# A change to a kernel

A Trainium2 kernel in Tile for eight cores. Each change is traced through the code before it is run; then its result is given, and at the end why.

## The inputs

From the reference program:

~~~python
D_MODEL = 1024
BATCH = 1
SEQ = 512
DEPTH = 2
GRID_W = 64
CTX_LEN = 256
HEAD_DIM = 64
BLOCK = 128
EPS = 1e-6
ROPE_THETA = 10000.0
NEG_INF = -1e30
A_HEADS = 4
A_KV_HEADS = 2
WINDOW = 128
B_HEADS = 4
B_Q_RANK = 192
B_KV_RANK = 128
B_NOPE = 64
B_ROPE = 32
B_V = 64
C_HEADS = 4
C_QK = 32
C_V = 64
D_HEADS = 4
D_KV_HEADS = 2
N_EXPERTS = 16
CAPACITY_FACTOR = 2
D_EXPERT = 1024
A_COLS = A_HEADS * HEAD_DIM + 2 * A_KV_HEADS * HEAD_DIM
B_COLS = B_Q_RANK + B_KV_RANK + B_ROPE
C_COLS = 4 * C_HEADS * C_QK + C_HEADS * C_V
D_COLS = D_HEADS * HEAD_DIM + 2 * D_KV_HEADS * HEAD_DIM
IN_COLS = A_COLS + B_COLS + C_COLS + D_COLS
COL_SPLITS = (A_COLS, A_COLS + B_COLS, A_COLS + B_COLS + C_COLS)
MIX_WIDTH = A_HEADS * HEAD_DIM + B_HEADS * B_V + C_HEADS * C_V + D_HEADS * HEAD_DIM
kernel_name = "hybrid_parallel_heads_diffusion_block"
_drawn_inputs = setup_float32
def setup_float32(seed: int = 0) -> dict:
    key = jax.random.key(0)
    ks = jax.random.split(key, 24)
    D, L = D_MODEL, DEPTH
    def nrm(i, shape, s):
        return jax.random.normal(ks[i], shape, jnp.float32) * s
    def gain(i, shape):
        return 1.0 + nrm(i, shape, 0.02)
    return {
        "x": nrm(0, (BATCH, SEQ, D), 1.0),
        "c": nrm(1, (BATCH, D), 1.0),
        "ctx": nrm(2, (BATCH, CTX_LEN, D), 1.0),
        "c_ctx": nrm(3, (D,), 1.0),
        "w_mod": nrm(4, (L, D, 6 * D), 0.5 * D ** -0.5),
        "b_mod": nrm(5, (L, 6 * D), 0.02),
        "g_attn": gain(6, (L, D)),
        "g_ffn": gain(7, (L, D)),
        "w_in": nrm(8, (L, D, IN_COLS), D ** -0.5),
        "a_sink": nrm(9, (L, A_HEADS), 0.5),
        "b_q_norm": gain(10, (L, B_Q_RANK)),
        "b_w_uq": nrm(11, (L, B_Q_RANK, B_HEADS * (B_NOPE + B_ROPE)), B_Q_RANK ** -0.5),
        "b_kv_norm": gain(12, (L, B_KV_RANK)),
        "b_w_ukv": nrm(13, (L, B_KV_RANK, B_HEADS * (B_NOPE + B_V)), B_KV_RANK ** -0.5),
        "c_lambda": nrm(14, (L, 4, C_QK), 0.1),
        "c_subln": gain(15, (L, C_V)),
        "d_q_norm": gain(16, (L, HEAD_DIM)),
        "d_k_norm": gain(17, (L, HEAD_DIM)),
        "w_out": nrm(18, (L, MIX_WIDTH, D), MIX_WIDTH ** -0.5),
        "w_router": nrm(19, (L, D, N_EXPERTS), D ** -0.5),
        "w_gate": nrm(20, (L, N_EXPERTS, D, D_EXPERT), D ** -0.5),
        "w_up": nrm(21, (L, N_EXPERTS, D, D_EXPERT), D ** -0.5),
        "w_down": nrm(22, (L, N_EXPERTS, D_EXPERT, D), D_EXPERT ** -0.5),
        "g_final": gain(23, (D,)),
    }
def setup_float32(seed=0):
    import zlib
    import numpy as np
    out = dict(_drawn_inputs(seed))
    spreads = {}
    factors = {'g_attn': 8.0,
     'g_ffn': 5.832,
     'a_sink': 8.0,
     'b_q_norm': 8.0,
     'b_w_uq': 2.691,
     'b_kv_norm': 8.0,
     'c_lambda': 2.997,
     'c_subln': 8.0,
     'd_q_norm': 8.0,
     'd_k_norm': 8.0,
     'g_final': 2.905}
    for name, (base, spread) in spreads.items():
        noise = np.random.default_rng([zlib.crc32(name.encode()), seed]).standard_normal(out[name].shape)
        drawn = base * np.exp(spread * noise) if base else spread * noise
        out[name] = __import__('jax').numpy.asarray(drawn.astype(out[name].dtype))
    for name, factor in factors.items():
        out[name] = (out[name] * factor).astype(out[name].dtype)
    return out
def setup_inputs():
    return {k: jnp.asarray(v).astype(jnp.bfloat16) for k, v in setup_float32(0).items()}
~~~

## The kernel

This version passes the check below. Parts that the changes do not touch are left out, as marked.

~~~python
import math
import ml_dtypes
import numpy as np
import concourse.bass as bass
from concourse import mybir
C8 = ("core_a", "core_b", "hbm")
G8 = [list(range(8))]
BF, F16, F32 = mybir.dt.bfloat16, mybir.dt.float16, mybir.dt.float32
ALU, ACTF, AX = mybir.AluOpType, mybir.ActivationFunctionType, mybir.AxisListType
P, D, T, NLAT, NCTX = 128, 1024, 96, 64, 32
EPS = 1e-6
DEPTH = 2
CHUNKS_COL = (0, 1, 3, 4)
NKB = 13
NVH = 12
VW = 129
def input_shard_spec():
    return {
        "x": (None, C8, None),
        "ctx": (None, C8, None),
        "c": (None, C8),
        "c_ctx": (C8,),
        "w_mod": (None, C8, None),
        "w_gate": (None, C8, None, None),
        "w_up": (None, C8, None, None),
        "w_down": (None, C8, None, None),
    }
# ... lines 28 to 60 left out
def kernel(tc, ins, outs):
    nc = tc.nc
    V, S, PE, PL, SY = nc.vector, nc.scalar, nc.tensor, nc.gpsimd, nc.sync
    def bc(ap, shape, *axes):
        for a in axes:
            ap = ap.unsqueeze(a)
        return ap.to_broadcast(shape)
# ... lines 68 to 76 left out
    iota_np = np.tile(np.arange(64, dtype=np.float32)[None] - 1000.0, (P, 1))
    iota_d = nc.inline_tensor(iota_np, name="iotam")
    def pool(name, bufs=1, **kw):
        return tc.tile_pool(name=name, bufs=bufs, **kw)
    with pool("const") as cst, pool("wslot", 5) as wsl, pool("wfix") as wfx, pool("small", 2) as sm:
        psum = {}
        class Banks:
            def __init__(self, name, pairs, singles, proj=0):
                self.cm = pool(name, space=bass.MemoryType.PSUM)
                self.n = (pairs, singles, proj)
            def __enter__(self):
                psum["p"], psum["n"] = self.cm.__enter__(), self.n
            def __exit__(self, *a):
                self.cm.__exit__(*a)
        def big():
            return psum["p"].tile([P, 1024], F32, name="big", tag="big", bufs=psum["n"][0])
        def one(shape=None, dt=F32):
            return psum["p"].tile(shape or [P, 512], dt, name="one", tag="one", bufs=psum["n"][1])
        def pjt():
            return psum["p"].tile([P, 512], F32, name="pj", tag="pj", bufs=psum["n"][2])
        def gate(dst, ev):
            PL.tensor_copy(dst, ev)
        pid = SY.partition_id()
        ccb = cst.tile([P, 2], BF, name="ccb")
        SY.dma_start(out=ccb[:, 0:1], in_=ins["c"][:, :].rearrange("a p -> p a"))
        SY.dma_start(out=ccb[:, 1:2], in_=ins["c_ctx"][:].unsqueeze(1))
        wm = [wsl.tile([P, 8192], BF, name="wslot") for _ in range(2)]
        xin = wm[0][0:T, 6144:7168]
        SY.dma_start(out=xin[0:64, :], in_=ins["x"][0])
        SY.dma_start(out=xin[64:96, :], in_=ins["ctx"][0])
        SY.dma_start(out=wm[0][:, 0:2048], in_=ins["w_mod"][0, :, 0:2048])
        c16 = cst.tile([P, 3 * P], BF, name="c16")
        SY.dma_start(out=c16[:], in_=cst16_d[:, :])
        identb, trib, onesb = c16[:, 0:P], c16[:, P:2 * P], c16[:, 2 * P:3 * P]
        id32 = cst.tile([P, P], F32, name="id32")
        SY.dma_start(out=id32[:], in_=id32_d[:, :])
        rows = cst.tile([P, P], BF, name="rows")
# ... lines 114 to 116 left out
        rows2 = cst.tile([8, P], BF, name="rows2")
        def win_src(l):
            return ins["w_in"][l].rearrange("(k p) c -> p k c", p=P)
        def load_bd(l):
            wbc = wfx.tile([P, 8, 1120], BF, name="wbc")
            return [wbc, None]
        def load_ad():
            return wsl.tile([P, 8, 1024], BF, name="wslot")
        def dma_b(w, l):
            SY.dma_start(out=w[0][:, :, 0:352], in_=win_src(l)[:, :, 512:864])
        def dma_d(w, l):
            SY.dma_start(out=w[1][:, :, 512:1024], in_=win_src(l)[:, :, 1632:2144])
        def dma_a(w, l):
            SY.dma_start(out=w[1][:, :, 0:512], in_=win_src(l)[:, :, 0:512])
        def dma_c(w, l):
            SY.dma_start(out=w[0][:, :, 352:864], in_=win_src(l)[:, :, 864:1376])
            SY.dma_start(out=w[0][:, :, 864:1120], in_=win_src(l)[:, :, 1376:1632])
        def load_b(l):
            uq = wfx.tile([P, 2, 384], BF, name="uq")
            SY.dma_start(out=uq[:, 0, :], in_=ins["b_w_uq"][l, 0:128])
            SY.dma_start(out=uq[0:64, 1, :], in_=ins["b_w_uq"][l, 128:192])
            ukv = wfx.tile([P, 512], BF, name="ukv")
            SY.dma_start(out=ukv[:], in_=ins["b_w_ukv"][l])
            return uq, ukv
        def load_wout(l, ev=None):
            w = wfx.tile([P, 8, D], BF, name="wout")
            s = ins["w_out"][l].rearrange("(k p) c -> p k c", p=P)
            for q in range(4):
                if ev is not None:
                    gate(w[:, 2 * q, 0:1], ev)
                SY.dma_start(out=w[:, 2 * q:2 * q + 2, :], in_=s[:, 2 * q:2 * q + 2, :])
            return w
        def load_exp(l, i, ev=None):
            e, nm = divmod(i, 3)
            w = wsl.tile([P, 8, D], BF, name="wslot")
            s = ins[("w_gate", "w_up", "w_down")[nm]][l, e].rearrange("(k p) c -> p k c", p=P)
            for q in range(4):
                if ev is not None:
                    gate(w[:, 2 * q, 0:1], ev)
                SY.dma_start(out=w[:, 2 * q:2 * q + 2, :], in_=s[:, 2 * q:2 * q + 2, :])
            return w
        rope = cst.tile([T, 96], F32, name="rope")
        SY.dma_start(out=rope[:], in_=rope_d[bass.ds(pid * T, T), :])
        bn_b = cst.tile([T, 2, 320], BF, name="bn_b")
        SY.dma_start(out=bn_b[:, :, 0:192], in_=ins["b_q_norm"][:, :].partition_broadcast(T))
        SY.dma_start(out=bn_b[:, :, 192:320], in_=ins["b_kv_norm"][:, :].partition_broadcast(T))
        win = load_bd(0)
        win[1] = load_ad()
# ... lines 165 to 167 left out
        dn_b = cst.tile([T, 2, 2, 64], BF, name="dn_b")
# ... lines 169 to 171 left out
        ones32 = cst.tile([P, P], F32, name="ones32")
        V.memset(ones32[:], 1.0)
        mhalf = cst.tile([P, 8], F32, name="mhalf")
        V.memset(mhalf[:], -0.5)
        NS = (64, 32)
        qA = [cst.tile([P, 2, 4, n], F16, name="qA%d" % n) for n in NS]
        qD = [cst.tile([P, 2, 4, n], F16, name="qD%d" % n) for n in NS]
        qB = [cst.tile([P, 2, 4, n], F16, name="qB%d" % n) for n in NS]
        qC = [cst.tile([P, 2, 4, 2, n], F16, name="qC%d" % n) for n in NS]
        qR = [cst.tile([T, 4, n], F16, name="qR%d" % n) for n in NS]
        for q in qC:
            PL.memset(q[:], 0.0)
        cols = cst.tile([P, P], F32, name="cols")
        mods = cst.tile([P, 2, 48, 2], F32, name="mods")
        xT = cst.tile([P, 8, T], F32, name="xT")
        cc4 = cst.tile([P, 4], BF, name="cc4")
        ident16 = cst.tile([P, P], F16, name="ident16")
        dn, sub = dn_b, cst.tile([T, 2, 64], F32, name="sub")
        neglam = cst.tile([T, 2], F32, name="neglam")
        wr = cst.tile([P, 2, 8, 16], F32, name="wr")
        wrm = cst.tile([P, 2, 2, 8, 16], F32, name="wrm")
        rbias = cst.tile([T, 2, 16], F32, name="rbias")
        snk = cst.tile([P, 2, 3], F32, name="snk")
        nsnk = cst.tile([P, 2, 3], F32, name="nsnk")
        maskS = cst.tile([P, 512], BF, name="maskS")
        maskT = cst.tile([P, 512], BF, name="maskT")
        iotam = cst.tile([P, 64], F32, name="iotam")
        cols2 = cst.tile([P, 8], F32, name="cols2")
        lam_init = [0.8 - 0.6 * math.exp(-0.3 * l) for l in range(2)]
        def mod_mm(dst, jobs):
            pt = one()
            for n, (w, c0) in enumerate(jobs):
                PE.matmul(pt[:, 4 * n:4 * n + 4], lhsT=w[:, c0:c0 + 128], rhs=cc4[:], start=True, stop=True)
            V.tensor_reduce(dst, pt[:, 0:4 * len(jobs)].rearrange("p (n h c) -> p n c h", h=2, c=2), AX.X, ALU.add)
        def gains(l, which):
            sc = mods[:, l, 8 + 24 * which:16 + 24 * which, :]
            g = cols[:, 16 * which + 8 * l:16 * which + 8 * l + 8]
            V.scalar_tensor_tensor(sc, sc, 1.0, bc(g, [P, 8, 2], 2), ALU.add, ALU.mult)
        def allgather_mod(dst, mine):
            with tc.collective(replica_groups=G8, shared_outs=[dst[:]], sems=1) as cc:
                inc = cc.remote_dma_broadcast_einops(dst[:], mine[:].rearrange("p a b -> p (a b)"), remote_sem=cc.sems[0], repeat="R p f -> S p R f")
                cc.wait_inc(cc.sems[0], inc, acquire=[dst[:]])
        def late_small():
            rb = wm[1][:, 6144:6400].rearrange("p (l k e) -> p l k e", l=2, k=8)
            SY.dma_start(out=rb, in_=ins["w_router"][:, :, :].rearrange("l (k p) e -> p l k e", p=P))
            PL.tensor_copy(wr[:], rb)
            SY.dma_start(out=rows2[:], in_=ins["g_final"][:].rearrange("(a b) -> a b", b=P))
            SY.dma_start(out=maskS[:], in_=ms_d[bass.ds(pid * P, P), :])
            SY.dma_start(out=maskT[:], in_=mt_d[bass.ds(pid * P, P), :])
            SY.dma_start(out=iotam[:], in_=iota_d[:, :])
            sub_b = wm[1][0:T, 6656:6784].rearrange("p (a b) -> p a b", a=2)
            lam_b = wm[1][0:T, 6400:6656].rearrange("p (a b c) -> p a b c", a=2, b=4)
            snk_b = wm[1][:, 6784:6792]
            SY.dma_start(out=snk_b, in_=ins["a_sink"][:, :].rearrange("a b -> (a b)").partition_broadcast(P))
            SY.dma_start(out=sub_b, in_=ins["c_subln"][:, :].partition_broadcast(T))
            SY.dma_start(out=lam_b, in_=ins["c_lambda"][:, :, :].partition_broadcast(T))
            lt = cst.tile([T, 2, 2, 32], F32, name="lt")
            lv = lam_b.rearrange("p l (a b) c -> p l a b c", b=2)
            PL.tensor_tensor(lt[:], lv[:, :, :, 0, :], lv[:, :, :, 1, :], ALU.mult)
            ls = cst.tile([T, 2, 2], F32, name="ls")
            V.tensor_reduce(ls[:], lt[:], AX.X, ALU.add)
            S.activation(ls[:], ls[:], ACTF.Exp)
            PL.tensor_tensor(neglam[:], ls[:, :, 1], ls[:, :, 0], ALU.subtract)
            for l in range(2):
                PL.tensor_scalar(neglam[:, l:l + 1], neglam[:, l:l + 1], -lam_init[l], 1.0, ALU.add, ALU.mult)
                PL.tensor_scalar(sub[:, l], sub_b[:, l], 1.0 - lam_init[l], 1.0, ALU.mult, ALU.mult)
            sv = snk_b.rearrange("p (l k j) -> p l k j", l=2, k=2)
            for j in range(2):
                PL.tensor_copy(snk[64 * j:64 * j + 64, :, 0:2], sv[64 * j:64 * j + 64, :, :, j])
            for kv in range(2):
                for j in range(2):
                    p0 = 64 * kv + 32 * j
                    PL.tensor_copy(snk[p0:p0 + 32, :, 2:3], sv[p0:p0 + 32, :, kv, j:j + 1])
            PL.tensor_scalar(nsnk[:], snk[:], -8.0, 1.0, ALU.mult, ALU.mult)
        def rsqrt_(t, v, scale, bias):
            u = sm.tile([t.shape[0], t.free_size()], F32, name="rsu%d" % t.free_size(), bufs=2)
            V.tensor_scalar(u[:], v, scale, bias, ALU.mult, ALU.add)
            PL.tensor_tensor(t, u[:], mhalf[0:t.shape[0], 0:t.free_size()], ALU.pow)
        def ssq_mm(pt, sq, w):
            for k in range(8):
                PE.matmul(pt[0:w, 0:1], lhsT=sq[:, k, 0:w], rhs=ones32[:, 0:1], start=(k == 0), stop=(k == 7))
        def inv_rms(w, actp):
            sq = actp.tile([P, 8, T], F32, name="sq")
            pt = one()
            for z in (0, 4):
                S.activation(sq[:, z:z + 4, 0:w], xT[:, z:z + 4, 0:w], ACTF.Square)
            ssq_mm(pt, sq, w)
            rc = actp.tile([T, 1], F32, name="rc")
            rsqrt_(rc[0:w], pt[0:w, 0:1], 1.0 / D, EPS)
            return rc
        def residual(po, l, g0, d0, n, w, actp):
            pv_ = po[:, 0:128 * n].rearrange("p (n c) -> p n c", c=128)
            for sg in range(2 if w == T else 1):
                a, b = ((0, 64), (64, 96))[sg]
                tmp = actp.tile([P, n, b - a], F32, name="tmp%d" % sg, bufs=2)
                V.tensor_tensor(tmp[:], pv_[:, :, a:b], bc(mods[:, l, g0 + d0:g0 + d0 + n, sg], [P, n, b - a], 2), ALU.mult)
                (PL if sg else V).tensor_tensor(xT[:, d0:d0 + n, a:b], xT[:, d0:d0 + n, a:b], tmp[:], ALU.add)
        def split(hi, lo, src):
            S.copy(hi, src)
            V.tensor_tensor(lo, src, hi, ALU.subtract)
        scale = {"A": 0.125, "D": 0.125, "B": 96.0 ** -0.5, "C": 32.0 ** -0.5}
        KB = {"B": (0, 0), "D": (0, 5), "A": (1, 0), "C": (1, 2)}
        VB = {"B": (0, 0), "D": (0, 4), "A": (1, 0), "C": (1, 2)}
        NK = (7, 6)
        for l in range(DEPTH):
# ... lines 277 to 281 left out
            with pool("attn%d" % l) as at:
                hh = at.tile([P, 8, T], F16, name="hh")
                hl = at.tile([P, 8, T], F16, name="hl")
                banks = Banks("psq%d" % l, 0, 4, 4)
                banks.__enter__()
                with pool("norm%d" % l) as nm_:
                    if l == 0:
                        ccs = nm_.tile([P, 2], F32, name="ccs")
# ... lines 290 to 295 left out
                        mp0 = nm_.tile([P, 16, 2], F32, name="mp0")
                        ma0 = nm_.tile([P, 8, 32], F32, name="ma0")
# ... lines 298 to 308 left out
                    if l == 0:
                        sqr = nm_.tile([T, D], F32, name="sqr")
                        rc0 = nm_.tile([T, 1], F32, name="rc0")
                        S.activation(sqr[:], xin, ACTF.Square, accum_out=rc0[:])
                        rc = nm_.tile([T, 1], F32, name="rc")
# ... lines 314 to 316 left out
                    dgn = nm_.tile([T, T], F32, name="dgn")
# ... lines 318 to 334 left out
                    xg_ = nm_.tile([P, 8, T], F32, name="xg_")
                    h32 = nm_.tile([P, 8, T], F32, name="h32")
# ... lines 337 to 344 left out
                with pool("kv%d" % l) as kvt:
                    kT = [kvt.tile([P, NK[x], 8, T], F16, name="kT%d" % x) for x in range(2)]
                    vg = [kvt.tile([P, 6, 6 * VW], F16, name="vg%d" % x) for x in range(2)]
                    ksend1 = kvt.tile([P, NK[1], T], F16, name="ksend1")
                    vsend1 = kvt.tile([T, 6, VW], F16, name="vsend1")
                    with pool("proj%d" % l) as pj:
                        def proj(dst, wt, c0, n):
                            i = 0
                            for hx in (hh, hl):
                                for k in range(8):
                                    PE.matmul(dst, lhsT=hx[:, k, :], rhs=wt[:, k, c0:c0 + n], start=(i == 0), stop=(i == 15))
                                    i += 1
                        ksend = [pj.tile([P, NK[0], T], F16, name="ksend0"), ksend1]
                        vsend = [pj.tile([T, 6, VW], F16, name="vsend0"), vsend1]
# ... lines 359 to 361 left out
                        def vput(kind, src, n):
                            x, h0 = VB[kind]
                            S.copy(vsend[x][:, h0:h0 + n, 0:64], src)
                            V.tensor_tensor(vsend[x][:, h0:h0 + n, 65:129], src, vsend[x][:, h0:h0 + n, 0:64], ALU.subtract)
                        def do_rope(dst1, dst2, src, cos, sin, H, half):
                            t1 = pj.tile([T, 512], F32, name="rt1", tag="rt1", bufs=2)
                            t2 = pj.tile([T, 512], F32, name="rt2", tag="rt2", bufs=1)
                            a = t1[:, 0:H * 2 * half].rearrange("p (h s d) -> p h s d", h=H, s=2)
                            b = t2[:, 0:H * 2 * half].rearrange("p (h s d) -> p h s d", h=H, s=2)
                            V.tensor_tensor(a, src, bc(cos, [T, H, 2, half], 1, 1), ALU.mult)
                            V.tensor_tensor(b, src, bc(sin, [T, H, 2, half], 1, 1), ALU.mult)
                            PL.tensor_tensor(dst1, a[:, :, 0], b[:, :, 1], ALU.subtract)
                            PL.tensor_tensor(dst2, b[:, :, 0], a[:, :, 1], ALU.add)
                        def place(kind, qf, kf, qt, d):
                            nq, nk = qf.shape[1], kf.shape[1]
                            x, kb = KB[kind]
                            krow = pj.tile([T, nk, 2, d], F16, name="krow%d" % (nk * d), bufs=2 if nk == 2 else 1)
                            S.copy(krow[:, :, 0], kf)
                            V.tensor_tensor(krow[:, :, 1], kf, krow[:, :, 0], ALU.subtract)
                            qrow = pj.tile([T, 2, nq, 2, d], F16, name="qrow", tag="qrow", bufs=2)
# ... lines 382 to 394 left out
                            for sg in range(ns):
                                a, b = ((0, 64), (64, 96))[sg]
                                eng = (S.copy, V.tensor_copy)[sg] if not last else V.tensor_copy
                                if kind == "C":
                                    for ab in range(2):
                                        r = slice(64 * ab, 64 * ab + 64)
                                        eng = V.tensor_copy if ab else S.copy
                                        for hl_ in range(2):
                                            eng(qt[sg][r, hl_, :, ab, :], pq[r, hl_, :, a:b])
                                else:
                                    eng(qt[sg][:], pq[:, :, :, a:b])
                        def exchange(x):
                            with tc.collective(replica_groups=G8, shared_outs=[kT[x][:], vg[x][:]], sems=2) as cc:
                                i1 = cc.remote_dma_broadcast_einops(kT[x][:], ksend[x][:], remote_sem=cc.sems[0], repeat="R p a c -> S p a R c")
                                i2 = cc.remote_dma_broadcast_einops(vg[x][:], vsend[x][:].rearrange("p h d -> p (h d)"), remote_sem=cc.sems[1],
                                                                    repeat="R (t i) c -> S (R i) t c", sizes={"t": 6, "i": 16})
                                cc.wait_inc(cc.sems[0], i1, acquire=[kT[x][:]])
                                cc.wait_inc(cc.sems[1], i2, acquire=[vg[x][:]])
                        pB = pjt()
                        proj(pB[0:T, 0:352], wbc, 0, 352)
                        junk = pj.tile([T, 384], F32, name="junk", tag="bd", bufs=2)
                        bl = pj.tile([T, 384], F32, name="bl", tag="bd", bufs=2)
                        bs = pj.tile([T, 2], F32, name="bs")
                        S.activation(junk[:, 0:192], pB[0:T, 0:192], ACTF.Square, accum_out=bs[:, 0:1], scale=(128.0 / 192.0) ** 0.5)
                        S.activation(junk[:, 192:320], pB[0:T, 192:320], ACTF.Square, accum_out=bs[:, 1:2])
                        rsqrt_(bs[:], bs[:], 1.0 / 128, EPS)
                        V.scalar_tensor_tensor(bl[:, 0:192], pB[0:T, 0:192], bs[:, 0:1], bn_b[:, l, 0:192], ALU.mult, ALU.mult)
                        V.scalar_tensor_tensor(bl[:, 192:320], pB[0:T, 192:320], bs[:, 1:2], bn_b[:, l, 192:320], ALU.mult, ALU.mult)
                        lr = pj.tile([T, 2, 320], F16, name="lr")
# ... lines 424 to 428 left out
                        lT = pj.tile([P, 2, 3, T], F16, name="lT")
                        S.copy(lT[:, :, 0::2], pt[:, :, 0::2, 0:T])
                        V.tensor_copy(lT[0:64, :, 1], pt[0:64, :, 1, 0:T])
                        kr = pj.tile([T, 32], F32, name="kr")
# ... lines 433 to 445 left out
                        qr = pj.tile([T, 4, 2, 16], F32, name="qr")
                        do_rope(qr[:, :, 0], qr[:, :, 1], pqv[:, :, 64:96].rearrange("p h (s d) -> p h s d", s=2), cos32, sin32, 4, 16)
                        place("B", pqv[:, :, 0:64], pkvv[:, :, 0], qB, 64)
                        rst = pj.tile([T, 5, 3, 32], F16, name="rst")
# ... lines 450 to 457 left out
                        for h in range(5):
                            PE.transpose(ptr[0:T, h, 0:T], rst[:, h].rearrange("p a b -> p (a b)"), ident16[0:T, 0:T])
                        S.copy(ksend[0][0:T, 4].rearrange("p (i t) -> p t i", t=6), ptr[0:T, 4, 0:T].rearrange("p (t i) -> p t i", t=6))
                        for sg in range(ns):
                            a, b = ((0, 64), (64, 96))[sg]
# ... lines 463 to 465 left out
                        dsq = pj.tile([T, 6, 64], F32, name="dsq", tag="bd", bufs=2)
                        pDv = pD[0:T, 0:384].rearrange("p (h d) -> p h d", d=64)
                        S.activation(dsq[:], pDv, ACTF.Square)
                        ds_ = pj.tile([T, 6], F32, name="ds_")
                        V.tensor_reduce(ds_[:], dsq[:], AX.X, ALU.add)
                        rsqrt_(ds_[:], ds_[:], 1.0 / 64, EPS)
                        dnr = pj.tile([T, 6, 64], F32, name="dnr", tag="bd", bufs=2)
                        V.tensor_tensor(dnr[:], pDv, bc(ds_[:], [T, 6, 64], 2), ALU.mult)
                        PL.tensor_tensor(dnr[:, 0:4], dnr[:, 0:4], bc(dn[:, 0, l, :], [T, 4, 64], 1), ALU.mult)
                        PL.tensor_tensor(dnr[:, 4:6], dnr[:, 4:6], bc(dn[:, 1, l, :], [T, 2, 64], 1), ALU.mult)
                        vput("D", pD[0:T, 384:512].rearrange("p (h d) -> p h d", d=64), 2)
                        def qk64(kind, src, qt):
                            ro = pj.tile([T, 6, 2, 32], F32, name="ro", tag="rrow", bufs=1)
                            do_rope(ro[:, :, 0], ro[:, :, 1], src, cos64, sin64, 6, 32)
                            rv_ = ro[:].rearrange("p h s d -> p h (s d)")
                            place(kind, rv_[:, 0:4], rv_[:, 4:6], qt, 64)
                        qk64("D", dnr[:].rearrange("p h (s d) -> p h s d", s=2), qD)
                        exchange(0)
                        pA = pjt()
                        proj(pA[0:T, :], wad, 0, 512)
                        vput("A", pA[0:T, 384:512].rearrange("p (h d) -> p h d", d=64), 2)
                        qk64("A", pA[0:T, 0:384].rearrange("p (h s d) -> p h s d", h=6, s=2), qA)
                        pC = pjt()
                        proj(pC[0:T, :], wbc, 352, 512)
                        pCv = pjt()
                        proj(pCv[0:T, 0:256], wbc, 864, 256)
                        rc = pj.tile([T, 16, 2, 16], F32, name="rc", tag="rrow", bufs=1)
                        do_rope(rc[:, :, 0], rc[:, :, 1], pC[0:T, :].rearrange("p (h s d) -> p h s d", h=16, s=2), cos32, sin32, 16, 16)
                        vput("C", pCv[0:T, 0:256].rearrange("p (h d) -> p h d", d=64), 4)
                        rcv = rc[:].rearrange("p h s d -> p h (s d)")
                        place("C", rcv[:, 0:8], rcv[:, 8:16], qC, 32)
                        exchange(1)
                        if l == 0:
                            late_small()
                            mp1 = at.tile([P, 80, 2], F32, name="mp1")
                            mod_mm(mp1[:], [(wm[0], 128 * j) for j in range(16, 48)] + [(wm[1], 128 * j) for j in range(48)])
                    banks.__exit__(None, None, None)
                    with pool("sdp%d" % l) as ap_, Banks("psa%d" % l, 3, 2):
                        om = ap_.tile([T, D], F32, name="om")
                        oc = ap_.tile([T, 4, 2, 64], F32, name="oc")
                        if l == 0:
                            ma1 = ap_.tile([P, 8, 160], F32, name="ma1")
                            allgather_mod(ma1, mp1)
                        ev = kT[1][:, 5, 7, 0:1]
                        if l == 0:
                            wo = load_wout(0, ev)
                            wexp = [load_exp(0, i, ev) for i in range(5)]
                        else:
                            wexp += [load_exp(1, i, ev) for i in range(2, 5)]
                        kTm = [kT[x][:].rearrange("p a r (i t) -> p a (r i) t", t=6) for x in range(2)]
                        vgv = [vg[x][:].rearrange("p t (h d) -> p t h d", d=VW) for x in range(2)]
                        def flat(ap):
                            return ap.rearrange("p b c -> p (b c)")
                        def scores(kind, g, lat):
# ... lines 520 to 522 left out
                            if kind in "AD":
                                qt = (qA if kind == "A" else qD)[sg_]
                                for kv in ([g] if lat else [0, 1]):
                                    r = slice(0, 128) if lat else slice(64 * kv, 64 * kv + 64)
                                    subs.append((r, [(kb + kv, P, flat(qt[:, s, 2 * kv:2 * kv + 2])) for s in (0, 1)], 1))
                                vh = [g] if lat else [0, 1]
                            elif kind == "C":
                                for i, h in enumerate([g] if lat else [2 * g, 2 * g + 1]):
                                    r = slice(0, 128) if lat else slice(64 * i, 64 * i + 64)
                                    subs.append((r, [(kb + h, P, flat(qC[sg_][:, s, h])) for s in (0, 1)], 1))
                                vh = [g] if lat else [2 * g, 2 * g + 1]
                            else:
                                hs = [2 * g, 2 * g + 1] if lat else range(4)
                                n = NS[sg_]
                                for i, h in enumerate(hs):
                                    subs.append((slice(n * i, n * i + n), [(4, T, qR[sg_][:, h]), (kb + h, P, qB[sg_][:, 0, h]), (kb + h, P, qB[sg_][:, 1, h])], 2))
                                vh = list(hs)
                            vh = [VB[kind][1] + v for v in vh]
                            st = big()
                            parts = [(0, 512, slice(0, 4)), (512, 768, slice(4, 6))] if lat else [(0, 256, slice(4, 6))]
                            for c0, c1, ts in parts:
                                msk = kind == "A" and lat and c0 == 0
                                for r, ops, nh in subs:
                                    for i, (b, n, q) in enumerate(ops[:nh]):
                                        PE.matmul(st[r, c0:c1], lhsT=q, rhs=kTm[x][0:n, b, :, ts], start=(i == 0), stop=(i == nh - 1 and not msk))
                                if msk:
                                    PE.matmul(st[:, c0:c1], lhsT=identb, rhs=maskS[:], start=False, stop=True)
                            nm = ap_.tile([P, 1], F32, name="nm", bufs=3)
# ... lines 551 to 553 left out
                            if kind == "A":
                                V.tensor_tensor(nm[:], nm[:], nsnk[:, l, sidx:sidx + 1], ALU.min)
                                nmb = ap_.tile([P, 1], BF, name="nmb", bufs=3)
                                V.tensor_copy(nmb[:], nm[:])
                                se = ap_.tile([P, 1], F32, name="se", bufs=4)
                                S.activation(se[:], nmb[:], ACTF.Exp, bias=snk[:, l, sidx:sidx + 1], scale=scale[kind])
                            dg = ap_.tile([P, P], BF, name="dg", bufs=3)
                            V.tensor_scalar(dg[:], identb, nm[:], None, ALU.mult)
                            return kind, g, lat, x, subs, vh, se, dg
                        def probs(kind, g, lat, x, subs, vh, se, dg):
                            nkt = range(6) if lat else range(4, 6)
                            n = len(nkt)
                            sT = big()
                            pT = ap_.tile([P, 6, P], F16, name="pT", bufs=2)
                            wide = [(0, 4), (4, 6)] if lat else [(0, 2)]
                            for a, b in wide:
                                PE.matmul(sT[:, 128 * a:128 * b], lhsT=onesb, rhs=bc(dg[:], [P, b - a, P], 1), start=True, stop=False, skip_group_check=True)
                                if kind == "A" and lat and a == 0:
                                    PE.matmul(sT[:, 0:512], lhsT=identb, rhs=maskT[:], start=False, stop=False, skip_group_check=True)
                            for ti, t in enumerate(nkt):
                                for r, ops, _ in subs:
                                    for i, (b, nr, q) in enumerate(ops):
                                        PE.matmul(sT[:, 128 * ti + r.start:128 * ti + r.stop], lhsT=kTm[x][0:nr, b, :, t], rhs=q, start=False,
                                                  stop=(i == len(ops) - 1), skip_group_check=True)
                            S.activation(pT[:, 0:n].rearrange("p a b -> p (a b)"), sT[:, 0:128 * n], ACTF.Exp, scale=scale[kind])
                            return pT
                        def values(kind, g, lat, x, subs, vh, se, dg, pT):
                            nkt = range(6) if lat else range(4, 6)
                            n = len(nkt)
                            nv = len(vh)
                            rd = ap_.tile([P, 4], F32, name="rd", bufs=3)
                            os_ = ap_.tile([P, 4, 64], F32, name="os", bufs=2)
                            for v0 in range(0, nv, 2):
                                v1 = min(nv, v0 + 2)
                                po = one()
                                pov = po[:, 0:(v1 - v0) * VW].rearrange("p (h d) -> p h d", d=VW)
                                for ti, t in enumerate(nkt):
                                    PE.matmul(pov, lhsT=pT[:, ti, :], rhs=vgv[x][:, t, vh[v0]:vh[v0] + v1 - v0, :], start=(ti == 0), stop=(ti == n - 1))
                                if kind == "A":
                                    V.tensor_scalar(rd[:, v0:v1], pov[:, :, 64], se[:], None, ALU.add)
                                    V.reciprocal(rd[:, v0:v1], rd[:, v0:v1])
                                else:
                                    V.reciprocal(rd[:, v0:v1], pov[:, :, 64])
                                pvs = ap_.tile([P, 2, VW], F32, name="pvs", bufs=2)
                                S.copy(pvs[:, 0:v1 - v0], pov)
                                PL.tensor_tensor(os_[:, v0:v1], pvs[:, 0:v1 - v0, 0:64], pvs[:, 0:v1 - v0, 65:129], ALU.add)
                            ncombo = 2 if lat else 4
                            rw = 64 if lat else 32
                            for c in range(ncombo):
                                if lat:
                                    vb = c if kind == "B" else 0
                                else:
                                    vb = c if kind == "B" else c // 2
                                hidx = (2 * g + c) if lat else ((4 * g + c) if kind == "C" else c)
                                p0 = rw * c
                                d0 = slice(0, 64) if lat else slice(64, 96)
                                if kind == "C":
                                    dst = oc[d0, hidx // 2, hidx % 2, :]
                                else:
                                    m0 = {"A": 0, "B": 256, "D": 768}[kind] + 64 * hidx
                                    dst = om[d0, m0:m0 + 64]
                                PL.tensor_scalar(dst, os_[p0:p0 + rw, vb, :], rd[p0:p0 + rw, vb:vb + 1], 1.0, ALU.mult, ALU.mult)
                        def differ():
                            cd = ap_.tile([T, 4, 64], F32, name="cd", tag="pvs", bufs=2)
                            V.scalar_tensor_tensor(cd[0:w], oc[0:w, :, 1], neglam[0:w, l:l + 1], oc[0:w, :, 0], ALU.mult, ALU.add)
                            cq = ap_.tile([T, 4, 64], F32, name="cq", tag="pvs", bufs=2)
                            S.activation(cq[0:w], cd[0:w], ACTF.Square)
                            cs = ap_.tile([T, 4], F32, name="cs")
                            V.tensor_reduce(cs[0:w], cq[0:w], AX.X, ALU.add)
                            rsqrt_(cs[0:w], cs[0:w], 1.0 / 64, EPS)
                            V.tensor_tensor(cd[0:w], cd[0:w], bc(sub[0:w, l, :], [w, 4, 64], 1), ALU.mult)
                            V.tensor_tensor(om[0:w, 512:768].rearrange("p (h d) -> p h d", d=64), cd[0:w], bc(cs[0:w], [w, 4, 64], 2), ALU.mult)
                        mh = ap_.tile([P, 8, T], F16, name="mh")
                        ml = ap_.tile([P, 8, T], F16, name="ml")
                        def collect(c0):
                            pt = one([P, 2, P], F32)
                            for i in range(2):
                                PE.transpose(pt[:, i, 0:w], om[0:w, 128 * (c0 + i):128 * (c0 + i) + 128], id32[0:w, 0:w])
                            split(mh[:, c0:c0 + 2, 0:w], ml[:, c0:c0 + 2, 0:w], pt[:, :, 0:w])
                        units = []
                        for kind, nl, nc_ in (("B", 2, 1), ("D", 2, 1), ("C", 4, 2), ("A", 2, 1)):
                            units += [(kind, g, True) for g in range(nl)]
                            if not last:
                                units += [(kind, g, False) for g in range(nc_)]
                            units += [kind]
                        real = [u for u in units if not isinstance(u, str)]
                        tail = {}
                        for i, u in enumerate(units):
                            if isinstance(u, str):
                                tail[real.index(units[i - 1])] = u
                        A_, B_ = {}, {}
                        nu = len(real)
                        for i in range(nu + 2):
                            if i < nu:
                                A_[i] = scores(*real[i])
                            if 1 <= i <= nu:
                                B_[i - 1] = probs(*A_[i - 1])
                            if i >= 2:
                                values(*A_[i - 2], B_[i - 2])
                                kind = tail.get(i - 2)
                                if kind == "C":
                                    differ()
                                if kind:
                                    collect({"A": 0, "B": 2, "C": 4, "D": 6}[kind])
                        if l == 0:
                            V.tensor_reduce(mods[:, 0, 16:48, :].rearrange("p a b -> p (a b)"), ma1[:, :, 0:64].rearrange("p r f -> p f r"), AX.X, ALU.add)
                            V.tensor_reduce(mods[:, 1].rearrange("p a b -> p (a b)"), ma1[:, :, 64:160].rearrange("p r f -> p f r"), AX.X, ALU.add)
                            V.tensor_tensor(mods[:, 0, 16:48, :], mods[:, 0, 16:48, :], bc(cols[:, 48:80], [P, 32, 2], 2), ALU.add)
                            V.tensor_tensor(mods[:, 1], mods[:, 1], bc(cols[:, 80:128], [P, 48, 2], 2), ALU.add)
                            gains(0, 1)
                            gains(1, 0)
                            gains(1, 1)
                            pt = one()
                            for ll in range(2):
                                for sg, (a, b) in enumerate(((0, 64), (64, 96))):
                                    PL.tensor_tensor(wrm[:, ll, sg], wr[:, ll], bc(mods[:, ll, 32:40, sg], [P, 8, 16], 2), ALU.mult)
                                    for k in range(8):
                                        PE.matmul(pt[a:b, 16 * ll:16 * ll + 16], lhsT=mods[:, ll, 24 + k, sg:sg + 1].to_broadcast([P, b - a]), rhs=wr[:, ll, k, :],
                                                  start=(k == 0), stop=(k == 7))
                            V.tensor_copy(rbias[:], pt[0:T, 0:32].rearrange("p (l e) -> p l e", l=2))
                        for z in range(4):
                            po = one()
                            for dc in range(2):
                                dcc = 2 * z + dc
                                i = 0
                                for k in (2, 3, 6, 7, 4, 5, 0, 1):
                                    for mx in (mh, ml):
                                        PE.matmul(po[:, 128 * dc:128 * dc + w], lhsT=wo[:, k, 128 * dcc:128 * dcc + 128], rhs=mx[:, k, 0:w], start=(i == 0), stop=(i == 15))
                                        i += 1
                            residual(po, l, 16, 2 * z, 2, w, ap_)
            nt = 4 if last else 6
            with pool("ffn%d" % l) as ff, Banks("psf%d" % l, 2, 4):
                oneh = ff.tile([P, 6, 2, T], F16, name="oneh")
                sgat = ff.tile([P, 6, 2, T], F16, name="sgat")
# ... lines 688 to 695 left out
                lg = ff.tile([T, 16], F32, name="lg")
                V.scalar_tensor_tensor(lg[0:w], pl_[0:w, 0:16], rc[0:w], rbias[0:w, l], ALU.mult, ALU.add)
                pt = big()
                for k in range(8):
                    PE.transpose(pt[0:w, 128 * k:128 * k + 128], xT[:, k, 0:w], id32[:])
                xs = ff.tile([T, D], F16, name="xs")
                S.activation(xs[0:w, 0:512], pt[0:w, 0:512], ACTF.Copy, scale=rc[0:w])
                V.tensor_scalar(xs[0:w, 512:1024], pt[0:w, 512:1024], rc[0:w], None, ALU.mult)
                rm = ff.tile([T, 1], F32, name="rm")
                V.tensor_reduce(rm[0:w], lg[0:w], AX.X, ALU.max, negate=True)
                af = ff.tile([T, 16], F32, name="af")
                rsum = ff.tile([T, 1], F32, name="rsum")
                S.activation(af[0:w], lg[0:w], ACTF.Exp, bias=rm[0:w], accum_out=rsum[0:w])
                V.reciprocal(rsum[0:w], rsum[0:w])
                V.tensor_scalar(af[0:w], af[0:w], rsum[0:w], None, ALU.mult)
                ag = ff.tile([P, nt, 2], F32, name="ag")
# ... lines 712 to 714 left out
                xg = ff.tile([P, nt, D], F16, name="xg", tag="xgsc")
                with tc.collective(replica_groups=G8, shared_outs=[xg[:]], sems=1) as cc:
                    inc = cc.remote_dma_broadcast_einops(xg[:], xs[0:w], remote_sem=cc.sems[0], repeat="R (t i) c -> S (R i) t c", sizes={"t": nt, "i": 16})
                    cc.wait_inc(cc.sems[0], inc, acquire=[xg[:]])
                if not last:
                    ev = ag[:, 0, 0:1]
                    win = load_bd(1)
                    gate(win[0][:, 0, 0:1], ev)
                    gate(win[0][:, 0, 352:353], ev)
                    gate(win[0][:, 0, 864:865], ev)
                    dma_b(win, 1)
                    wb = load_b(1)
                    dma_c(win, 1)
                    wo = load_wout(1, ev)
                rank = ff.tile([P, nt, 2], F32, name="rank")
                rj = ff.tile([P, 512], F32, name="rj")
                rk = ff.tile([P, 512], F32, name="rk")
                nag = ff.tile([P, nt], F32, name="nag")
                V.tensor_scalar(nag[:], ag[:, :, 1], -1.0, None, ALU.mult)
                for e in range(2):
# ... lines 735 to 737 left out
                    for t in range(nt):
                        a, b = (0, 512) if t < 4 else (512, 768)
                        if e == 0:
                            V.tensor_scalar(rj[:, 0:b - a], pt[:, a:b], ag[:, t, e:e + 1], None, ALU.is_gt, ALU.add, accum_out=rank[:, t, e:e + 1])
                        else:
                            S.activation(rk[:, 0:b - a], pt[:, a:b], ACTF.Sign, bias=nag[:, t:t + 1], accum_out=rank[:, t, e:e + 1])
                msk = ff.tile([P, nt, 2], BF, name="msk")
                V.tensor_scalar(msk[:, 0:4, 0], rank[:, 0:4, 0], 64.0, None, ALU.is_lt)
                V.tensor_scalar(msk[:, 0:4, 1], rank[:, 0:4, 1], -384.0, None, ALU.is_lt)
                if not last:
                    V.tensor_scalar(msk[:, 4:6, 0], rank[:, 4:6, 0], 32.0, None, ALU.is_lt)
                    V.tensor_scalar(msk[:, 4:6, 1], rank[:, 4:6, 1], -192.0, None, ALU.is_lt)
# ... lines 750 to 753 left out
                for i, (t0, a, b) in enumerate(before):
                    PE.matmul(pcv[:, a:b], lhsT=onesb, rhs=bc(msk[:, t0], [P, b - a, 2], 1), start=False, stop=(i == len(before) - 1), skip_group_check=True)
                slot = ff.tile([P, nt, 2], F32, name="slot")
                V.scalar_tensor_tensor(slot[:], msk[:], -1000.0, pcv, ALU.mult, ALU.add)
                sg4 = ff.tile([P, nt, 2], F32, name="sg4")
                V.tensor_scalar(sg4[:], ag[:], 16.0, None, ALU.mult)
# ... lines 760 to 764 left out
                xe = ff.tile([P, 8, 2, T], F16, name="xe")
# ... lines 766 to 783 left out
                sgT = ff.tile([T, 2, nt, P], F16, name="sgT")
# ... lines 785 to 789 left out
                ys = ff.tile([T, 2, D], F16, name="ys")
                hids = []
                for e in range(2):
                    wg, wu = wexp[3 * e:3 * e + 2]
                    hid = ff.tile([P, 8, T], F16, name="hid", bufs=2)
                    hids.append(hid)
                    for z in range(2):
# ... lines 797 to 804 left out
                        sg = ff.tile([P, 4, T], F32, name="sg", bufs=2)
# ... lines 806 to 814 left out
                sc_ = ff.tile([P, nt, D], F16, name="sc_", tag="xgsc")
                rv = [ff.tile([w, 8, 512], F16, name="rv%d" % h) for h in range(2)]
# ... lines 817 to 841 left out
        with pool("fin") as fn, Banks("psz", 1, 2):
# ... lines 843 to 846 left out
            xn = fn.tile([P, 8, NLAT], F32, name="xn")
# ... lines 848 to 851 left out
            fo = fn.tile([NLAT, D], BF, name="fo")
            S.activation(fo[:, 0:512], pt[0:64, 0:512], ACTF.Copy, scale=rc[0:64])
            V.tensor_scalar(fo[:, 512:1024], pt[0:64, 512:1024], rc[0:64], None, ALU.mult)
            fa = fn.tile([NLAT, 8, D], BF, name="fa")
# ... lines 856 to 860 left out
~~~

## The check

Each version is built for the chip and then run in the instruction-level simulator with its race detector on. The run must end, and the outputs must be finite and agree with the reference within bounds. A version can fail by a data race, a semaphore race, a deadlock, NaN or inf, wrong values, a read of memory that it has not written, or a refusal by the build. The simulator fills memory that was never written with NaN and refuses most reads of bytes that still belong to an earlier tile. Tile gives a tile its slot at its first write; tiles of one tag take their slots in the order in which the code first writes them, while other ready work may be reordered; a deadlock over slots is found when the kernel is built.

## Change 1, to the kernel above

~~~diff
--- before.py
+++ after.py
@@ -141,18 +141,18 @@
         def load_wout(l, ev=None):
             w = wfx.tile([P, 8, D], BF, name="wout")
             s = ins["w_out"][l].rearrange("(k p) c -> p k c", p=P)
+            if ev is not None:
+                gate(w[:, 0:8:2, 0:1], bc(ev, [P, 4, 1], 1))
             for q in range(4):
-                if ev is not None:
-                    gate(w[:, 2 * q, 0:1], ev)
                 SY.dma_start(out=w[:, 2 * q:2 * q + 2, :], in_=s[:, 2 * q:2 * q + 2, :])
             return w
         def load_exp(l, i, ev=None):
             e, nm = divmod(i, 3)
             w = wsl.tile([P, 8, D], BF, name="wslot")
             s = ins[("w_gate", "w_up", "w_down")[nm]][l, e].rearrange("(k p) c -> p k c", p=P)
+            if ev is not None:
+                gate(w[:, 0:8:2, 0:1], bc(ev, [P, 4, 1], 1))
             for q in range(4):
-                if ev is not None:
-                    gate(w[:, 2 * q, 0:1], ev)
                 SY.dma_start(out=w[:, 2 * q:2 * q + 2, :], in_=s[:, 2 * q:2 * q + 2, :])
             return w
         rope = cst.tile([T, 96], F32, name="rope")
@@ -489,6 +489,9 @@
                         proj(pC[0:T, :], wbc, 352, 512)
                         pCv = pjt()
                         proj(pCv[0:T, 0:256], wbc, 864, 256)
+                        if l == 0:
+                            mp1 = at.tile([P, 80, 2], F32, name="mp1")
+                            mod_mm(mp1[:], [(wm[0], 128 * j) for j in range(16, 48)] + [(wm[1], 128 * j) for j in range(48)])
                         rc = pj.tile([T, 16, 2, 16], F32, name="rc", tag="rrow", bufs=1)
                         do_rope(rc[:, :, 0], rc[:, :, 1], pC[0:T, :].rearrange("p (h s d) -> p h s d", h=16, s=2), cos32, sin32, 16, 16)
                         vput("C", pCv[0:T, 0:256].rearrange("p (h d) -> p h d", d=64), 4)
@@ -497,8 +500,6 @@
                         exchange(1)
                         if l == 0:
                             late_small()
-                            mp1 = at.tile([P, 80, 2], F32, name="mp1")
-                            mod_mm(mp1[:], [(wm[0], 128 * j) for j in range(16, 48)] + [(wm[1], 128 * j) for j in range(48)])
                     banks.__exit__(None, None, None)
                     with pool("sdp%d" % l) as ap_, Banks("psa%d" % l, 3, 2):
                         om = ap_.tile([T, D], F32, name="om")
@@ -583,6 +584,7 @@
                             nv = len(vh)
                             rd = ap_.tile([P, 4], F32, name="rd", bufs=3)
                             os_ = ap_.tile([P, 4, 64], F32, name="os", bufs=2)
+                            povs = []
                             for v0 in range(0, nv, 2):
                                 v1 = min(nv, v0 + 2)
                                 po = one()
@@ -594,9 +596,9 @@
                                     V.reciprocal(rd[:, v0:v1], rd[:, v0:v1])
                                 else:
                                     V.reciprocal(rd[:, v0:v1], pov[:, :, 64])
-                                pvs = ap_.tile([P, 2, VW], F32, name="pvs", bufs=2)
-                                S.copy(pvs[:, 0:v1 - v0], pov)
-                                PL.tensor_tensor(os_[:, v0:v1], pvs[:, 0:v1 - v0, 0:64], pvs[:, 0:v1 - v0, 65:129], ALU.add)
+                                for v in range(v0, v1):
+                                    S.activation(os_[:, v], pov[:, v - v0, 65:129], ACTF.Copy, scale=rd[:, v:v + 1])
+                                povs.append(pov)
                             ncombo = 2 if lat else 4
                             rw = 64 if lat else 32
                             for c in range(ncombo):
@@ -612,11 +614,11 @@
                                 else:
                                     m0 = {"A": 0, "B": 256, "D": 768}[kind] + 64 * hidx
                                     dst = om[d0, m0:m0 + 64]
-                                PL.tensor_scalar(dst, os_[p0:p0 + rw, vb, :], rd[p0:p0 + rw, vb:vb + 1], 1.0, ALU.mult, ALU.mult)
+                                V.scalar_tensor_tensor(dst, povs[vb // 2][p0:p0 + rw, vb % 2, 0:64], rd[p0:p0 + rw, vb:vb + 1], os_[p0:p0 + rw, vb, :], ALU.mult, ALU.add)
                         def differ():
-                            cd = ap_.tile([T, 4, 64], F32, name="cd", tag="pvs", bufs=2)
+                            cd = ap_.tile([T, 4, 64], F32, name="cd", tag="cd", bufs=2)
                             V.scalar_tensor_tensor(cd[0:w], oc[0:w, :, 1], neglam[0:w, l:l + 1], oc[0:w, :, 0], ALU.mult, ALU.add)
-                            cq = ap_.tile([T, 4, 64], F32, name="cq", tag="pvs", bufs=2)
+                            cq = ap_.tile([T, 4, 64], F32, name="cq", tag="cd", bufs=2)
                             S.activation(cq[0:w], cd[0:w], ACTF.Square)
                             cs = ap_.tile([T, 4], F32, name="cs")
                             V.tensor_reduce(cs[0:w], cq[0:w], AX.X, ALU.add)
@@ -650,11 +652,14 @@
                                 B_[i - 1] = probs(*A_[i - 1])
                             if i >= 2:
                                 values(*A_[i - 2], B_[i - 2])
-                                kind = tail.get(i - 2)
-                                if kind == "C":
+                                if tail.get(i - 2) == "C":
                                     differ()
-                                if kind:
-                                    collect({"A": 0, "B": 2, "C": 4, "D": 6}[kind])
+                                if i - 2 == nu - 1:
+                                    due = [j for j in tail if j >= i - 5]
+                                else:
+                                    due = [i - 5] if i - 5 in tail else []
+                                for j in due:
+                                    collect({"A": 0, "B": 2, "C": 4, "D": 6}[tail[j]])
                         if l == 0:
                             V.tensor_reduce(mods[:, 0, 16:48, :].rearrange("p a b -> p (a b)"), ma1[:, :, 0:64].rearrange("p r f -> p f r"), AX.X, ALU.add)
                             V.tensor_reduce(mods[:, 1].rearrange("p a b -> p (a b)"), ma1[:, :, 64:160].rearrange("p r f -> p f r"), AX.X, ALU.add)
~~~

### Trace

1. The hunks in order.
   - `load_wout` and `load_exp`: four one-column gates become one strided gate on `w[:, 0:8:2, 0:1]`, issued before the four DMAs (tags `wout`, `wslot`).
   - `mp1` and its `mod_mm` move from after `late_small()` to just after the `pCv` projection (pool `at`, PSUM tag `one`, tiles `wm[0]`, `wm[1]`, `cc4`).
   - `values`: `pvs` goes. ScalarE writes `os_` as lo·rd from PSUM, `povs` keeps the PSUM views, and VectorE writes `om`/`oc` in place of GpSimd.
   - `differ`: tag `pvs` becomes `cd`.
   - Main loop: `collect` runs three units later.

2. Gate shapes. `ev = kT[1][:, 5, 7, 0:1]` is [128, 1]. `bc(ev, [P, 4, 1], 1)` unsqueezes it to [128, 1, 1] and broadcasts to [128, 4, 1]. The destination takes k = 0, 2, 4, 6 at column 0, also [128, 4, 1]. For `load_wout(1, ev)`, `ev = ag[:, 0, 0:1]` has the same shape. Other callers may sit in omitted lines, but the old `gate(w[:, 2 * q, 0:1], ev)` already required a [P, 1] SBUF operand. GpSimd reads SBUF only here.

3. Does each DMA still wait for its gate? DMA q writes `w[:, 2q:2q+2, :]`, which contains the gated element (2q, 0). The four gate elements meet DMAs 0 to 3 once each, so each DMA has a write-after-write edge to the gate. The gate is still the first write, so it claims the slot. `ev` is produced before either loader is called, so no backward wait appears.

4. Moved `mod_mm`: who writes its inputs? The jobs read `wm[0]` columns 2048 to 6143 and `wm[1]` columns 0 to 6143, with `rhs=cc4[:]`. The loads of those columns and the write of `cc4` are in omitted lines. The printed text between the new place and the old one is `do_rope`, `vput`, `place`, `exchange(1)` and `late_small()`. `late_small` writes `wm[1]` only from column 6144 up, outside the jobs' columns. `place` is partly left out; its arguments are `rcv` and `qC`, and as a function of those it is not a place for a weight load. No printed producer is stepped over.

5. Slots for the moved call. `banks` is `Banks("psq%d" % l, 0, 4, 4)`: four `pj` and four `one` banks, eight in all. The 80 jobs of 4 columns use 320 of a bank's 512 columns. Each matmul is a complete `start=True, stop=True` group, so clearing the bank's bits loses no sum. The one tile is released after the `tensor_reduce`. `pC` and `pCv` are under another tag and have later VectorE and ScalarE readers independent of it. `mp1` is still made before `allgather_mod(ma1, mp1)` and under the same `l == 0`.

6. PSUM slots in `values`. `Banks("psa%d" % l, 3, 2)` gives three two-bank `big` tiles and two `one` banks. `povs` now holds every `po` until the final loop. Could a unit need three? The largest `vh` is B context, `list(range(4))`, so `v0` is 0 then 2: two tiles. C context has `vh` of two, and A and D context two, hence one tile. The third `one` tile (next unit or `collect`) is first written after all uses of these two in code order. The chain reciprocal, ScalarE copy, VectorE combine needs nothing from that later tile, so the slot wait is not a cycle.

7. The ScalarE write: `S.activation(os_[:, v], pov[:, v - v0, 65:129], ACTF.Copy, scale=rd[:, v:v + 1])`. Both sides are [128, 64], and `scale` is a [128, 1] SBUF operand, which the Trainium skill's ScalarE page allows as a per-partition pointer. For B context, v = 2, 3 use local heads 0, 1 of the second `po`. `rd[:, v0:v1]` was written by `reciprocal` just before. Are all 128 rows defined? B latent fills two 64-row blocks, B context four 32-row blocks, and the A, C and D subs cover 0:128 or two 64-row halves. The `pT` columns therefore cover all output partitions.

8. The combine reads `povs[vb // 2][p0:p0+rw, vb % 2, 0:64]` in PSUM, `rd` as pointer scalar, and `os_[p0:p0+rw, vb, :]` in SBUF. Only one tensor input is from PSUM, as the PSUM page requires. Trips: B context c = 0, 1, 2, 3 gives tile 0/0/1/1, local head 0/1/0/1, p0 = 0/32/64/96. C context gives vb = 0, 0, 1, 1, all in tile 0. Latent B gives vb = 0, 1; other latent kinds give vb = 0. All indices stay inside what was written, and hi·rd + lo·rd equals the old (hi + lo)·rd apart from rounding.

9. Is the partition shift legal on VectorE? Latent c = 1 reads partitions 64 to 127 and writes 0 to 63; context c = 3 reads 96 to 127 and writes 64 to 95. Starts are quadrant-aligned and the 64-row blocks start at 0 or 64. The VectorE page keeps the input and output start quadrants as separate states in its held model, so differing ones are an ordinary case there. Its hang condition needs two SBUF tensor inputs in different quadrants; here there is one SBUF tensor, and the scalar shares its start p0.

10. Same-bank reads: for latent B, the combine for c = 0 depends through `os_` only on the ScalarE copy of v = 0, while the copy of v = 1 still reads the same bank. The PSUM page says read against read of two engines collides. Is it ordered? Tile's bank tracker serializes any same-bank pair of two engines within one tensor, reads included, and both views belong to one `po`. That also orders the reciprocal against the copies.

11. Reuse of `os_` (2 buffers), `rd` (3) and `nm`: `os_` is fully consumed by the combines of its own unit. `om` and `oc` lose GpSimd as writer; the VectorE writes carry tracked dependencies to `differ` and `collect`. Tag `pvs` held 2 × 1032 bytes per partition and `cd` holds 2 × 1024, so the pool does not grow.

12. `collect` for l = 0: real units are B 0–2, D 3–5, C 6–11, A 12–14, nu = 15, tails 2, 5, 11, 14. At i = 7 comes B (0 to 4 finished nothing due), at i = 10 comes D, and at i = 16 = nu + 1 the condition `j >= 11` gives C then A. For l = 1: nu = 10, tails 1, 3, 7, 9; i = 6 gives B, i = 8 gives D, and i = 11 gives `j >= 6`, so 7 and 9. Each kind is collected exactly once.

13. Is each `collect` after its data? Unit j is written at i = j + 2 and collected at j + 5 or at the end. `differ()` runs at i = 13 (l = 0) or 9 (l = 1), before C's collect at 16 or 11. Kinds occupy disjoint `om` columns, so a later unit does not overwrite pending ones. All four pairs of `mh`/`ml` chunks exist before the output projection, which reads all k.

14. Weighing: no fault was met. The riskiest new access is VectorE and ScalarE sharing a `po` bank while the tile lives longer; it is closed by the same-bank serialization within one tensor and by two `po` at most per unit against two slots. The partition-shifted VectorE write is the next risk, resting on aligned starts. The forecast is a pass.

Verdict before the run: it passes the check (chance of passing: 87 in 100).

### Result

The version passed the check.

## Why change 1 passed

A near version read memory that it had not written, or went out of bounds:

~~~text
concourse.bass_interp.WorkerFailure: Worker process crashed during simulation: 1 (exit code 1), 2 (exit code 1), 3 (exit code 1), 4 (exit code 1), 5 (exit code 1), 6 (exit code 1), 7 (exit code 1), 8 (exit code 1)
Worker 1 raised RuntimeError: Attempt to read data for sbuf tensor mh_742 (id: 114) accessed memory that's potentially conflicting with
- rt1_477 (line 367, id: 93)
(The other workers' errors are in this exception's `raised`, and on stderr.)
~~~

From that version to this one:

~~~diff
--- before.py
+++ after.py
@@ -656,5 +656,5 @@
                                     differ()
                                 if i - 2 == nu - 1:
-                                    due = [j for j in tail if j > i - 5]
+                                    due = [j for j in tail if j >= i - 5]
                                 else:
                                     due = [i - 5] if i - 5 in tail else []
~~~

The easiest place to break was the delayed flush. `collect` now runs three units later, so whatever is still pending must go out on the last trip, `i - 2 == nu - 1`.

In layer 0, `nu` is 15 and the tails are 2 (B), 5 (D), 11 (C) and 14 (A). The single-index branch `due = [i - 5]` collects B at i = 7 and D at i = 10. The last trip is i = 16, where `i - 5` is exactly 11. On that trip only the list comprehension runs, so `j >= i - 5` must include 11.

The near version wrote `j > i - 5` and kept only 14. C was then never collected, and chunks 4 and 5 of `mh` and `ml` were never written. The projection loop `for k in (2, 3, 6, 7, 4, 5, 0, 1)` still reads them. The message reports exactly a read of `mh_742` over bytes still belonging to `rt1_477`, a tile of the closed `proj` pool. It names neither the layer nor the chunk; layer 0 and k = 4 are likely, because in layer 1 (`nu` 10, tails 1, 3, 7, 9, last i = 11) `j > 6` still gives 7 and 9.

The rule comes from the check and the message: the simulator refuses most reads of bytes of an earlier tile before the new tile writes them. On a chip that read would likely give stale data (not run).

The trace in hindsight. Steps 12 and 13 decided it: they recount the tails, include 11 through `j >= 11` at i = 16, and place `differ()` at i = 13 before that collection. Step 14 ranked the shared `po` bank as riskiest rather than this flush boundary, though the boundary was checked. 

Step 4 rested on left-out lines for the loads of `wm` and the write of `cc4`; step 3 likewise for the write of `ag`. The result settles at the build that two `one` slots suffice, and in the simulator that those inputs are ready and that the shifted VectorE writes are accepted. It settles nothing about bank timing or those writes on the chip.

To carry over. When work in a software-pipelined loop is postponed by a fixed lag, list by hand the pending items at the last trip, including the one whose normal turn falls exactly there, and check that each is flushed once before its reader.
